# A change to a kernel

A Trainium2 kernel in Tile. Each change is traced through the code before it is run; then its result is given, and at the end why.

## The inputs

From the reference program:

~~~python
D_MODEL = 1024
BATCH = 1
SEQ = 512
DEPTH = 2
N_META = 16
S5_GROUP = 16
S5_GROUPS = D_MODEL // S5_GROUP
S5_STATE = 64
N_HEADS = 16
HEAD_DIM = D_MODEL // N_HEADS
D_FF = ((8 * D_MODEL + 3 * 256 - 1) // (3 * 256)) * 256
Q_BLOCK = 128
N_A_LAYERS = DEPTH // 2
N_B_LAYERS = DEPTH - N_A_LAYERS
RMS_EPS = 1e-6
DT_MIN = 1e-3
DT_MAX = 1e-1
kernel_name = "s5_yoco_stickbreaking_hybrid"
_drawn_inputs = setup_inputs
def setup_inputs(seed: int = 0) -> dict:
    key = jax.random.key(seed)
    ks = jax.random.split(key, 24)
    f32 = jnp.float32
    G, P, C = S5_GROUPS, S5_STATE, S5_GROUP
    HD = N_HEADS * HEAD_DIM
    x = jax.random.normal(ks[0], (BATCH, SEQ, D_MODEL), f32)
    meta_tokens = jax.random.normal(ks[1], (N_META, D_MODEL), f32)
    norm_mix = 1.0 + 0.02 * jax.random.normal(ks[2], (DEPTH, D_MODEL), f32)
    norm_ffn = 1.0 + 0.02 * jax.random.normal(ks[3], (DEPTH, D_MODEL), f32)
    n_idx = jnp.arange(P, dtype=f32)
    s5_a_re = -0.5 + 0.01 * jax.random.normal(ks[4], (N_A_LAYERS, G, P), f32)
    s5_a_im = math.pi * n_idx + 0.01 * jax.random.normal(ks[5], (N_A_LAYERS, G, P), f32)
    s5_log_dt = jax.random.uniform(ks[6], (N_A_LAYERS, G), f32, math.log(DT_MIN), math.log(DT_MAX))
    s5_b_re = jax.random.normal(ks[7], (N_A_LAYERS, G, P, C), f32) * (2 * C) ** -0.5
    s5_b_im = jax.random.normal(ks[8], (N_A_LAYERS, G, P, C), f32) * (2 * C) ** -0.5
    s5_c_re = jax.random.normal(ks[9], (N_A_LAYERS, G, C, P), f32) * P ** -0.5
    s5_c_im = jax.random.normal(ks[10], (N_A_LAYERS, G, C, P), f32) * P ** -0.5
    s5_d = jax.random.normal(ks[11], (N_A_LAYERS, D_MODEL), f32)
    s5_w_glu = jax.random.normal(ks[12], (N_A_LAYERS, D_MODEL, 2 * D_MODEL), f32) * D_MODEL ** -0.5
    norm_kv = 1.0 + 0.02 * jax.random.normal(ks[13], (D_MODEL,), f32)
    w_kv = jax.random.normal(ks[14], (D_MODEL, 2 * HD), f32) * D_MODEL ** -0.5
    w_q = jax.random.normal(ks[15], (N_B_LAYERS, D_MODEL, HD), f32) * D_MODEL ** -0.5
    w_o = jax.random.normal(ks[16], (N_B_LAYERS, HD, D_MODEL), f32) * HD ** -0.5
    w_ffn_in = jax.random.normal(ks[17], (DEPTH, D_MODEL, 2 * D_FF), f32) * D_MODEL ** -0.5
    w_ffn_out = jax.random.normal(ks[18], (DEPTH, D_FF, D_MODEL), f32) * D_FF ** -0.5
    norm_final = 1.0 + 0.02 * jax.random.normal(ks[19], (D_MODEL,), f32)
    return {"x": x, "meta_tokens": meta_tokens, "norm_mix": norm_mix, "norm_ffn": norm_ffn,
            "s5_a_re": s5_a_re, "s5_a_im": s5_a_im, "s5_log_dt": s5_log_dt,
            "s5_b_re": s5_b_re, "s5_b_im": s5_b_im, "s5_c_re": s5_c_re, "s5_c_im": s5_c_im,
            "s5_d": s5_d, "s5_w_glu": s5_w_glu, "norm_kv": norm_kv, "w_kv": w_kv,
            "w_q": w_q, "w_o": w_o, "w_ffn_in": w_ffn_in, "w_ffn_out": w_ffn_out,
            "norm_final": norm_final}
def setup_inputs(seed=0):
    import zlib
    import numpy as np
    out = dict(_drawn_inputs(seed))
    spreads = {}
    factors = {'norm_mix': 5.137,
     'norm_ffn': 2.989,
     's5_a_re': 8.0,
     'norm_kv': 4.878,
     'norm_final': 2.846}
    for name, (base, spread) in spreads.items():
        noise = np.random.default_rng([zlib.crc32(name.encode()), seed]).standard_normal(out[name].shape)
        drawn = base * np.exp(spread * noise) if base else spread * noise
        out[name] = __import__('jax').numpy.asarray(drawn.astype(out[name].dtype))
    for name, factor in factors.items():
        out[name] = (out[name] * factor).astype(out[name].dtype)
    return out
~~~

## The kernel

This version passes the check below. Parts that the changes do not touch are left out, as marked.

~~~python
import math
from contextlib import ExitStack
import numpy as np
import concourse.bass as bass
import concourse.tile as tile
from concourse import mybir
from concourse._compat import with_exitstack
F32 = mybir.dt.float32
F32R = mybir.dt.float32r
BF16 = mybir.dt.bfloat16
I32 = mybir.dt.int32
ACTF = mybir.ActivationFunctionType
ALU = mybir.AluOpType
PSUM = bass.MemoryType.PSUM
DRAM = bass.MemoryType.DRAM
D = 1024
KD = D // 128
NTOK = 528
NREAL = 512
T = 8
NCH = NTOK // T
NG = 64
NPAIR = NG // 2
NST = 64
# ... lines 25 to 30 stand in the diff
FILLS = {3: (3, 3), 4: (5, 4), 5: (4, 4), 6: (5, 5), 7: (2, 3), 8: (2, 4), 9: (2, 5)}
N1F = len(GLU1)
PAIRS = (6, 0, 4, 1, 3, 2, 5, 7)
HD = 64
DFF = 2816
KF = DFF // 128
EPS = 1e-6
# ... lines 38 to 43 stand in the diff
    nc = tc.nc
    pe, dve, act, pool, sp = nc.tensor, nc.vector, nc.scalar, nc.gpsimd, nc.sync
    base = ctx.enter_context(tc.tile_pool(name="base", bufs=1))
    raw_p = ctx.enter_context(tc.tile_pool(name="wraw", bufs=3))
    wh_p = ctx.enter_context(tc.tile_pool(name="wh", bufs=3))
    wl_p = ctx.enter_context(tc.tile_pool(name="wl", bufs=3))
    rs_p = ctx.enter_context(tc.tile_pool(name="rs", bufs=1))
    x_p = ctx.enter_context(tc.tile_pool(name="xs", bufs=1))
    dram = ctx.enter_context(tc.tile_pool(name="dram", bufs=1, space=DRAM))
    h = [base.tile([128, NTOK], F32, tag=f"h{k}", name=f"h{k}") for k in range(KD)]
    gv = base.tile([128, 7, KD], F32, tag="gv", name="gv")
    ident = base.tile([128, 128], F32, tag="ident", name="ident")
# ... lines 56 to 111 stand in the diff
            kk = k0 + k
            if k == split_at and k > 0:
                w_split(state["use"] - 1 + AHEAD)
            terms = list(enumerate(((wh, xh), (wh, xl), (wl, xh))))
            order = [(j, c) for j in terms for c in cols]
            if by_bank and k == 0:
                order.sort(key=lambda t: t[1])
            for (j, (w, x)), (pc, c0, n) in order:
                pe.matmul(ps[pc][:, 0:n], lhsT=w[:, k, :], rhs=x[kk][:, c0:c0 + n],
                          start=(first and k == 0 and j == 0), stop=(last and k == nk - 1 and j == 2))
            yield
    def mm_tile(ps, xh, xl, cols, first=True, last=True):
        for _ in mm_steps([ps[:, 0], ps[:, 1]], xh, xl, cols, first, last):
            pass
    COLS_A = [(0, 0, 264), (1, 264, 264)]
    def x_tiles(n, lo=0, hi=KD, pre="x"):
        a = [x_p.tile([128, n], F32R, tag=f"{pre}h{k}", name=f"xh{k}") for k in range(lo, hi)]
        b = [x_p.tile([128, n], F32R, tag=f"{pre}l{k}", name=f"xl{k}") for k in range(lo, hi)]
        return a, b
    def split_x(k, xh, xl, n, gain):
        if gain is None:
            act.activation(out=xh[k], in_=h[k][:, 0:n], func=ACTF.Copy)
            dve.tensor_tensor(out=xl[k], in0=h[k][:, 0:n], in1=xh[k], op=ALU.subtract)
        else:
# ... lines 136 to 141 stand in the diff
            e.tensor_tensor(out=ssq, in0=h[k][:, 0:n], in1=h[k][:, 0:n], op=ALU.mult)
        else:
            sq = rs_p.tile([128, NTOK], F32, tag="sq", name="sq")
            e.tensor_tensor(out=sq[:, 0:n], in0=h[k][:, 0:n], in1=h[k][:, 0:n], op=ALU.mult)
            e.tensor_tensor(out=ssq, in0=ssq, in1=sq[:, 0:n], op=ALU.add)
    def new_ssq(n):
        t = rs_p.tile([128, NTOK], F32, tag="ssq", name="ssq")
        return t[:, 0:n]
    def make_rstd(ps, ssq, n, tmp, mid=None):
        m = n // 2
# ... lines 152 to 158 stand in the diff
        act.preload_act_table_set("natural_log_exp_and_others")
        act.activation(out=t, in_=v, func=ACTF.Ln)
        act.activation(out=rn, in_=t, func=ACTF.Exp, scale=-0.5)
        if mid:
            mid()
        dve.tensor_tensor(out=t, in0=rn, in1=rn, op=ALU.mult)
        dve.tensor_tensor(out=t, in0=t, in1=v, op=ALU.mult)
        dve.tensor_scalar(out=t, in0=t, scalar1=-0.5, scalar2=1.5, op0=ALU.mult, op1=ALU.add)
        dve.tensor_tensor(out=rn, in0=rn, in1=t, op=ALU.mult)
        return r
    sp.dma_start(out=gv, in_=gvec)
    dve.memset(ones, 1.0)
    dve.memset(epsc, EPS)
    act.preload_act_table_set("trig_and_small")
    with ExitStack() as s5x:
        s5 = s5x.enter_context(tc.tile_pool(name="s5", bufs=1))
        psum = s5x.enter_context(tc.tile_pool(name="psA", bufs=3, space=PSUM))
        pstg = s5x.enter_context(tc.tile_pool(name="psS", bufs=1, space=PSUM))
        def bank2(name):
            return psum.tile([128, 2, 512], F32, tag="b2", name=name)
        def bank1(name):
            return pstg.tile([128, 512], F32, tag=name, name=name)
        ct = s5.tile([128, NPAIR, NCH], F32, tag="ct", name="ct")
        st = s5.tile([128, NPAIR, NCH], F32, tag="st", name="st")
# ... lines 183 to 189 left out
        phx = s5.tile([128, NCH, 24], I32, tag="parts", name="phx")
# ... lines 191 to 194 left out
        io1 = s5x.enter_context(tc.tile_pool(name="io1", bufs=1))
# ... lines 196 to 200 left out
        opd, uu, ett_, oo, stg, vps, ysbs, es, es_b = {}, {}, {}, {}, {}, {}, {}, {}, {}
# ... lines 202 to 211 left out
        def e_stage(o):
# ... lines 213 to 222 left out
            ta = io1.tile([128, 4, n, CH], F32, tag="ta", name="ta")
            tb = io1.tile([128, 4, n, CH], F32, tag="tb", name="tb")
# ... lines 225 to 267 left out
        with tc.tile_pool(name="init", bufs=1) as ini:
# ... lines 269 to 284 left out
                sq = ini.tile([128, 8, NCH], F32, tag=f"sq{j}", name="sq")
# ... lines 286 to 470 left out
        oc = s5x.enter_context(tc.tile_pool(name="oct", bufs=1))
        oc2 = s5x.enter_context(tc.tile_pool(name="oct2", bufs=2))
        oc3 = s5x.enter_context(tc.tile_pool(name="oct3", bufs=3))
# ... lines 474 to 489 left out
            ot = oc3.tile([128, 8, n, CH], F32, tag="ot", name="ot")
            to = oc.tile([128, 8, n, CH], F32, tag="to", name="to")
# ... lines 492 to 570 left out
        def glu1():
            prev = None
            def evac():
                j = len(part)
                if j in (0, 2):
                    t = rs_p.tile([128, 2, 264], F32, tag=("sq", "rstd")[j // 2], name="part")
                elif j < 6:
                    t = x_p.tile([128, 2, 264], F32, tag={1: "sh0", 3: "sl0", 4: "sh1", 5: "sl1"}[j], name="part")
                elif j < 9:
                    if j == 6:
                        big.append(s5.tile([128, 3, 2, 264], F32, tag="parts", name="parts"))
# ... lines 582 to 606 left out
        for i in range(0, KD + 3):
# ... lines 608 to 637 left out
            elif 0 <= b - 1 < KD:
# ... lines 639 to 645 left out
            if inb:
                z_out(b)
            if ina:
                v_mm(a)
            fill(fl[1])
            if i == 2:
# ... lines 652 to 658 stand in the diff
            if j_ == KD - 1:
                pv = [bank1("sb"), bank1("sc")]
                mm_tile(pg, zh, zl, COLS_A)
                act.activation(out=sg, in_=pg[:, :, 0:264], func=ACTF.Sigmoid)
                for _ in mm_steps(pv, zh, zl, COLS_A):
# ... lines 664 to 673 stand in the diff
                mm_tile(pg, zh, zl, COLS_A)
                if 2 * f + 1 < N1F:
                    dve.tensor_tensor(out=part[2 * f + 1], in0=part[2 * f + 1], in1=pg[:, :, 0:264], op=ALU.add)
                    act.activation(out=sg, in_=part[2 * f + 1], func=ACTF.Sigmoid)
                    dve.tensor_tensor(out=part[2 * f], in0=part[2 * f], in1=pv[:, :, 0:264], op=ALU.add)
                    dve.tensor_tensor(out=sg, in0=sg, in1=part[2 * f], op=ALU.mult)
                elif 2 * f < N1F:
                    act.activation(out=sg, in_=pg[:, :, 0:264], func=ACTF.Sigmoid)
                    dve.tensor_tensor(out=part[2 * f], in0=part[2 * f], in1=pv[:, :, 0:264], op=ALU.add)
                    dve.tensor_tensor(out=sg, in0=sg, in1=part[2 * f], op=ALU.mult)
                else:
# ... lines 685 to 754 stand in the diff
        qk = ax.enter_context(tc.tile_pool(name="qk", bufs=2))
        pj = ax.enter_context(tc.tile_pool(name="pj", bufs=3, space=PSUM))
        pz = ax.enter_context(tc.tile_pool(name="pz", bufs=2, space=PSUM))
        pw = ax.enter_context(tc.tile_pool(name="pw", bufs=2, space=PSUM))
        pp = ax.enter_context(tc.tile_pool(name="pp", bufs=1, space=PSUM))
        def bank(pool_, tag):
            return pool_.tile([128, 512], F32, tag=tag, name=tag)
        keep = ac.tile([128, 128], F32, tag="keep", name="keep")
        hide = rs_p.tile([128, NTOK], F32, tag="sq", name="hide")
        sp.dma_start(out=keep, in_=c_mask[0])
        pool.memset(hide[:, 128:512], 0.0)
        sp.dma_start(out=hide[:, 0:128], in_=c_mask[1])
        qlz = [[ac.tile([128, NREAL], F32R, tag=f"qlz{e}{j}", name="qlz") for e in range(2)] for j in range(2)]
        vm = [ac.tile([128, 2, 128], F32R, tag=f"vm{j}", name="vm") for j in range(2)]
# ... lines 769 to 774 left out
        for j in range(1, 4):
            th, tl = (ac.tile([128, 2, NREAL], F32R, tag=f"{t}{j}", name=f"{t}{j}") for t in ("xqh", "xql"))
            xqh += [th[:, k] for k in range(2)]
            xql += [tl[:, k] for k in range(2)]
        of = [ac.tile([128, NREAL], F32, tag=f"of{k}", name=f"of{k}") for k in range(KD)]
        khl, qhh, ql, vhl = {}, {}, {}, {}
        later, now = [], [0]
        rb = []
        def scaled(ps, src_ps):
            dve.tensor_tensor(out=ps[:, 0:264], in0=src_ps[0][:, 0:264], in1=rb[0][:, 0:264], op=ALU.mult)
            dve.tensor_tensor(out=ps[:, 264:528], in0=src_ps[1][:, 0:264], in1=rb[0][:, 264:528], op=ALU.mult)
        def hold(it):
            next(it)
            for _ in it:
                yield
        def split_q(lo, hi):
            for k in range(lo, hi):
                split_x(k, xqh, xql, NREAL, G_MIX1)
        def proj_k(hp):
            ps = [bank(pj, "pj"), bank(pj, "pj")]
            it = hold(mm_steps(ps, kvh, kvl, COLS_A, split_at=5, by_bank=hp > 0))
            if not rb:
                for _ in range(5):
                    next(it)
# ... lines 799 to 805 stand in the diff
            scaled(kf, ps)
            def piece(hh_):
                t = qk.tile([128, NTOK], F32R, tag=f"k{hh_}", name=f"k{hh_}")
                a, b = 64 * hh_, 64 - 64 * hh_
                act.activation(out=t[a:a + 64], in_=kf[a:a + 64], func=ACTF.Copy)
                dve.tensor_tensor(out=t[b:b + 64], in0=kf[a:a + 64], in1=t[a:a + 64], op=ALU.subtract)
                khl[2 * hp + hh_] = t
            for hh_ in range(2):
                later.append((now[0] + (1 + 2 * hh_ if hp else 5), lambda hh_=hh_: piece(hh_)))
            yield
        def proj_q(hp):
            ps = bank(pj, "pj")
            yield from hold(mm_steps([ps], xqh, xql, [(0, 0, NREAL)], split_at=1))
            qf = ac.tile([128, NTOK], F32, tag="kf", name="qf")[:, 0:NREAL]
            dve.scalar_tensor_tensor(out=qf, in0=ps, scalar=0.125, in1=rb[0][:, 0:NREAL], op0=ALU.mult, op1=ALU.mult)
            def piece(hh_):
                th = qk.tile([128, NREAL], F32R, tag=f"qh{hh_}", name=f"qh{hh_}")
# ... lines 823 to 825 left out
                tl = qlz[hp % 2][hh_]
# ... lines 827 to 841 left out
            vf = ac.tile([128, NTOK], F32, tag="kf" if hp else "ob", name="vf")
# ... lines 843 to 865 left out
        def att_z(hd, i):
# ... lines 867 to 874 left out
            ga = ac.tile([128, n], F32, tag=f"ga{i}", name=f"ga{i}")
# ... lines 876 to 883 left out
            elif i == 1:
                scan(0, 400, 1.0)
                last = units.pop((hd, "last"))
# ... lines 887 to 898 left out
        def att_t(hd, gi):
# ... lines 900 to 926 left out
            tl = ac.tile([128, off], F32R, tag=f"wl{gi}", name="wtl")
# ... lines 928 to 930 left out
        def att_pv(hd):
            hp, hh_ = divmod(hd, 2)
            ps = bank(pp, "pv")
            t, m = vhl[hp]
            seq = [(kt, i) for kt in (3, 2, 1, 0, 4) for i in range(1 if kt == 4 else 2)]
# ... lines 936 to 939 left out
            ob = ac.tile([128, NTOK], F32, tag="ob", name="ob")[0:64, 0:NREAL]
            act.activation(out=ob, in_=ps[64:128], func=ACTF.Copy)
            dve.tensor_tensor(out=of[hp][64 * hh_:64 * hh_ + 64], in0=ps[0:64], in1=ob, op=ALU.add)
        def micro(w):
            ev = {}
            def put(hd, zs, ts, pv):
                for i, s_ in enumerate(zs):
                    ev.setdefault(s_, []).append(lambda i=i: att_z(hd, i))
                for g, s_ in enumerate(ts):
                    ev.setdefault(s_, []).append(lambda g=g: att_t(hd, g))
                if pv is not None:
                    ev.setdefault(pv, []).append(lambda: att_pv(hd))
# ... lines 952 to 969 left out
        def o_mm(wd, ps, k):
            wh, wl = wd[0]
            for j, (w, x) in enumerate(((wh, oh), (wh, ol), (wl, oh))):
                pe.matmul(ps, lhsT=w[:, k, :], rhs=x[k], start=(k == 0 and j == 0), stop=(k == KD - 1 and j == 2))
        def o_pre():
            def spare(j):
                return lambda: [ac.tile([128, 8, 128], F32R, tag=f"{t}{j}", name=t) for t in ("xqh", "xql")]
# ... lines 977 to 1000 left out
        for w in range(2 * KD + 2):
            ev = micro(w)
            for s_ in range(12):
                now[0] = 12 * w + s_
                next(steps_it, None)
                while later and later[0][0] <= now[0]:
                    later.pop(0)[1]()
                for e in ev.get(s_, []):
                    e()
        osplit(KD - 1)
        for _ in steps_it:
            pass
        opre.append((w_next(0), bank(pz, "z")))
# ... lines 1014 to 1020 stand in the diff
                o_mm(wd, ps, KD - 1)
                if d < 2:
                    w_split(state["split"])
            else:
# ... lines 1025 to 1070 stand in the diff
                dve.tensor_tensor(out=tt, in0=rr, in1=rr, op=ALU.mult)
                dve.scalar_tensor_tensor(out=tt, in0=tt, scalar=-0.5, in1=vv, op0=ALU.mult, op1=ALU.mult)
# ... lines 1073 to 1079 stand in the diff
        def scale(c, k, r):
            dve.scalar_tensor_tensor(out=fo[k][:, cs(c)], in0=h[k][:, cs(c)], scalar=gv[:, G_FIN, k:k + 1], in1=r, op0=ALU.mult, op1=ALU.mult)
            q = sp if k % 2 else act
            q.dma_start(out=out[k][:, cs(c)], in_=fo[k][:, cs(c)])
        box = {}
        def h1():
            box["rp"] = sums(0)
            box["rr"] = chain(0, box["rp"])
        def h2():
# ... lines 1089 to 1095 stand in the diff
            scale(0, k, box["rb"])
        rr1 = chain(1, rp1)
        for k in range(3, KD):
            scale(0, k, box["rb"])
# ... lines 1100 to 1106 stand in the diff
def _pack(i):
    f = np.float32
    a = {k: np.asarray(v) for k, v in i.items()}
    tok = np.concatenate([a["meta_tokens"], a["x"][0]], 0)
    c = np.ascontiguousarray
    o = {}
    o["xu"] = c(tok.reshape(NCH, T, NG, CH)[:, ::-1].transpose(1, 3, 2, 0).reshape(128, NG, NCH))
    o["xn"] = c(tok[::-1].T.reshape(KD, 128, NTOK).transpose(1, 0, 2))
# ... lines 1115 to 1123 left out
    gu = gp(g0)
    def dup(x, y):
        return np.concatenate([x.transpose(1, 0, 2), y.transpose(1, 0, 2)], 0)
    c1, c2, b2 = dup(cr, cr), dup(ci, ci), dup(br, bi)
# ... lines 1128 to 1141 left out
    def pw(w, order=None):
        kt, n = w.shape[0] // 128, w.shape[1] // 128
# ... lines 1144 to 1158 left out
def kernel(**inputs):
# ... lines 1160 to 1166 left out
    for name in _ORDER:
        arrays[f"in_{name}"] = packed[name]
        args.append(nc.dram_tensor(f"in_{name}", packed[name].shape, _mybir.dt.float32, kind="ExternalInput").ap())
    args.append(nc.dram_tensor("out_0", (KD, 128, NREAL), _mybir.dt.float32, kind="ExternalOutput").ap())
# ... lines 1171 to 1175 left out
~~~

## The check

Each version is built for the chip and then run in the instruction-level simulator with its race detector on. The run must end, and the outputs must be finite and agree with the reference within bounds. A version can fail by a data race, a semaphore race, a deadlock, NaN or inf, wrong values, a read of memory that it has not written, or a refusal by the build. The simulator fills memory that was never written with NaN and refuses most reads of bytes that still belong to an earlier tile. Tile gives a tile its slot at its first write; tiles of one tag take their slots in the order in which the code first writes them, while other ready work may be reordered; a deadlock over slots is found when the kernel is built. The race detector takes semaphore waits and drains, with what follows from them, as order. Queue order serves between TensorE's matmuls and transposes, except in the row-tile case below; on another engine it does not order a compute instruction's write after an earlier compute instruction's read, whatever the distance. It also counts as data races, when nothing orders them, two engines on one PSUM bank and 32-partition quadrant, reads included; two matmuls from different row tiles of one tiling mode into one bank and quadrant; and two Pool instructions in which different Q7 cores both read or both write the same 16 partitions, the cores being counted from each operand's start partition. A wait on an engine's compute instruction covers its earlier compute instructions. Most reads of SBUF or PSUM bytes last written under another tensor's name are refused, padding included.

## Change 1, to the kernel above

~~~diff
--- before.py
+++ after.py
@@ -25,6 +25,21 @@
 CH = 16
 NH = 16
 AHEAD = 2
+BAHEAD = 4
+CHUNKS = ((0, 6), (6, 14), (14, 22))
+WHICH = {1: "A11", 2: "A12", 3: "S4", 4: "A22", 5: "S1", 6: "S2", 7: "S3"}
+XOF = {1: "B11", 2: "B21", 3: "B22", 4: "T4", 5: "T1", 6: "T2", 7: "T3"}
+def products(f0, f1):
+    out = []
+    for f in range(f0, f1):
+        if f == 0:
+            out += [(1, 0), (1, 1), (5, 0), (5, 1)]
+        elif f > 1:
+            out += [(1, f), (5, f)]
+        if f > f0:
+            out += [(3, f - 1), (4, f - 1)]
+        out += [(6, f), (2, f), (7, f)]
+    return out + [(3, f1 - 1), (4, f1 - 1)]
 SQB = 6
 PADW = (T - 1) * CH
 GLU1 = (2, 2, 2, 3, 3, 3, 4, 4, 5, 5, 5, 6, 7)
@@ -38,6 +53,11 @@
 MAGIC = 12582912.0
 G_MIX0, G_FFN0, G_KV, G_MIX1, G_FFN1, G_FIN, G_D = range(7)
 OFF = {0: 0, 1: 128, 2: 256, 3: 384}
+class Off:
+    def __init__(self, d, k0):
+        self.d, self.k0 = d, k0
+    def __getitem__(self, k):
+        return self.d[k - self.k0]
 @with_exitstack
 def trunk_kernel(ctx, tc, xu, xn, prm, octp, gvec, c_id, c_rev, c_i16, c_blk, c_mask,
                  w_glu, w_in0, w_out0, w_kv, w_q, w_o, w_in1, w_out1, out):
@@ -56,56 +76,144 @@
     ones = base.tile([128, 128], F32, tag="ones", name="ones")
     epsc = base.tile([128, 1], F32, tag="epsc", name="epsc")
     steps = []
+    lq, step_of = [], {}
+    def add_d(src, f, k0, nk):
+        lq.append((len(steps), src, f, k0, nk, "w", len(steps)))
+        steps.append(("d", src, f, k0, nk))
     def add_w(src, n, kt):
         for f in range(n):
-            k0 = 0
-            while k0 < kt:
-                nk = min(8, kt - k0)
-                steps.append((src, f, k0, nk))
-                k0 += nk
+            for k0 in range(0, kt, 8):
+                add_d(src, f, k0, min(8, kt - k0))
+    def add_ffn(L, w_in, w_out):
+        seen = set()
+        for f0, f1 in CHUNKS:
+            for m, f in products(f0, f1):
+                if f not in seen:
+                    seen.add(f)
+                    for e in range(2):
+                        home = "w" if f % 2 == 0 or (f == 1 and e == 0) else "gu"[e]
+                        lq.append((("g", "u")[e] + str((L, f)), w_in, 2 * f + e, 0, KD, home, len(steps)))
+                step_of[L, m, f] = len(steps)
+                steps.append(("b", L, m, f))
+            for d in range(KD):
+                add_d(w_out, d, f0, f1 - f0)
     for f in range(N1F):
-        steps.append((w_glu, f, 0, GLU1[f]))
+        add_d(w_glu, f, 0, GLU1[f])
     for f in (2 * p_ + j for p_ in PAIRS for j in ((0, 1) if p_ != PAIRS[-1] else (1, 0))):
         k0 = GLU1[f] if f < N1F else 0
-        steps.append((w_glu, f, k0, KD - k0))
-    add_w(w_in0, 2 * KF, KD)
-    add_w(w_out0, KD, KF)
+        add_d(w_glu, f, k0, KD - k0)
+    add_ffn(0, w_in0, w_out0)
     for hp in range(KD):
         kqv = [(w_kv, hp, 0, KD), (w_q, hp, 0, KD), (w_kv, KD + hp, 0, KD)]
-        steps.extend(kqv if hp else [kqv[0], kqv[2], kqv[1]])
+        for a in (kqv if hp else [kqv[0], kqv[2], kqv[1]]):
+            add_d(*a)
     add_w(w_o, KD, KD)
-    add_w(w_in1, 2 * KF, KD)
-    add_w(w_out1, KD, KF)
+    add_ffn(1, w_in1, w_out1)
     raws, splits, alt = {}, {}, []
     state = {"load": 0, "split": 0, "use": 0}
+    scope, sums, half = {}, {}, []
+    def last_split(key):
+        if isinstance(key, int):
+            return key
+        L, f = eval(key[1:])
+        return step_of[L, 2 if key[0] == "g" else 4, f]
+    homes = {}
+    free_at = []
+    for key, *_, home, first in lq:
+        past = homes.setdefault(home if home == "w" else (home, key.split(",")[0][1:]), [])
+        bufs = {"w": 3, "g": 1, "u": 2}[home]
+        free_at.append(last_split(past[-bufs]) if len(past) >= bufs else -1)
+        past.append(key)
+    def loads_to(i, horizon):
+        while state["load"] < len(lq):
+            key, src, f, k0, nk, home, first = lq[state["load"]]
+            if free_at[state["load"]] >= state["split"] or first > i + horizon:
+                return
+            if home == "w":
+                r = raw_p.tile([128, 8, 128], F32, tag="raw", name=f"raw{state['load']}")
+            else:
+                L = int(key[2])
+                if L not in scope:
+                    return
+                r = scope[L].tile([128, 8, 128], F32, tag=f"raw{home}", name=f"raw{home}", bufs={"g": 1, "u": 2}[home])
+            sp.dma_start(out=r[:, 0:nk, :], in_=src[f, :, k0 * 128:(k0 + nk) * 128].rearrange("p (k m) -> p k m", m=128))
+            raws[key] = r
+            state["load"] += 1
     def w_load(n):
-        while state["load"] <= min(n, len(steps) - 1):
-            i = state["load"]
-            src, f, k0, nk = steps[i]
-            r = raw_p.tile([128, 8, 128], F32, tag="raw", name=f"raw{i}")
-            sp.dma_start(out=r[:, 0:nk, :], in_=src[f, :, k0 * 128:(k0 + nk) * 128].rearrange("p (k m) -> p k m", m=128))
-            raws[i] = r
-            state["load"] += 1
+        loads_to(n, 0)
+    def sum_tile(L, f, tag):
+        if (L, f, tag) == (0, 0, "S1") or (L, f, tag) == (1, 0, "S1"):
+            t = rs_p.tile([128, NTOK], F32, tag="rstd", name="S1")
+            return t[:, 0:512].rearrange("p (k m) -> p k m", m=128)
+        return scope[L].tile([128, 4, 128], F32, tag=tag, name=tag, bufs=2)
+    def make_sum(L, f, tag):
+        g, u = raws[f"g{(L, f)}"], raws[f"u{(L, f)}"]
+        a11, a12, a21, a22 = g[:, 0:4], g[:, 4:8], u[:, 0:4], u[:, 4:8]
+        t = sum_tile(L, f, tag)
+        a, b, op = {"S1": (a21, a22, ALU.add), "S2": (sums.get((L, f, "S1")), a11, ALU.subtract),
+                    "S3": (a11, a21, ALU.subtract), "S4": (a12, sums.get((L, f, "S2")), ALU.subtract)}[tag]
+        pool.tensor_tensor(out=t, in0=a, in1=b, op=op)
+        sums[L, f, tag] = t
+    def all_sums(L, f):
+        for tag in ("S1", "S2", "S3", "S4"):
+            if (L, f, tag) not in sums:
+                make_sum(L, f, tag)
+    def block(L, m, f):
+        g, u = raws.get(f"g{(L, f)}"), raws.get(f"u{(L, f)}")
+        which = WHICH[m]
+        if which in ("A11", "A12"):
+            return None if g is None else g[:, 0:4] if which == "A11" else g[:, 4:8]
+        if which == "A22":
+            return None if u is None else u[:, 4:8]
+        return sums.get((L, f, which))
+    def sums_ahead(i, to):
+        for j in range(max(0, i - 4), min(i + to, len(steps) - 1) + 1):
+            if steps[j][0] == "b" and steps[j][2] == 5 and f"u{(steps[j][1], steps[j][3])}" in raws and steps[j][1] in scope:
+                all_sums(steps[j][1], steps[j][3])
     def w_split(n):
         while state["split"] <= min(n, len(steps) - 1):
             i = state["split"]
-            w_load(i + 2)
-            src, f, k0, nk = steps[i]
-            r = raws.pop(i)[:, 0:nk, :]
-            if alt:
-                wh, wl = alt.pop(0)()
+            if steps[i][0] == "d":
+                loads_to(i, 2)
+                src, f, k0, nk = steps[i][1:]
+                r = raws.pop(i)[:, 0:nk, :]
+                if alt:
+                    wh, wl = alt.pop(0)()
+                else:
+                    wh = wh_p.tile([128, 8, 128], F32R, tag="wh", name=f"wh{i}")
+                    wl = wl_p.tile([128, 8, 128], F32R, tag="wl", name=f"wl{i}")
+                act.activation(out=wh[:, 0:nk, :], in_=r, func=ACTF.Copy)
+                dve.tensor_tensor(out=wl[:, 0:nk, :], in0=r, in1=wh[:, 0:nk, :], op=ALU.subtract)
+                splits[i] = (wh, wl)
             else:
-                wh = wh_p.tile([128, 8, 128], F32R, tag="wh", name=f"wh{i}")
-                wl = wl_p.tile([128, 8, 128], F32R, tag="wl", name=f"wl{i}")
-            act.activation(out=wh[:, 0:nk, :], in_=r, func=ACTF.Copy)
-            dve.tensor_tensor(out=wl[:, 0:nk, :], in0=r, in1=wh[:, 0:nk, :], op=ALU.subtract)
-            splits[i] = (wh, wl)
+                _, L, m, f = steps[i]
+                loads_to(i, 11)
+                sums_ahead(i, 5)
+                r = block(L, m, f)
+                if r is None:
+                    return
+                if half:
+                    wh, wl = half.pop()
+                else:
+                    wh_ = wh_p.tile([128, 8, 128], F32R, tag="wh", name=f"wh{i}")
+                    wl_ = wl_p.tile([128, 8, 128], F32R, tag="wl", name=f"wl{i}")
+                    half.append((wh_[:, 4:8], wl_[:, 4:8]))
+                    wh, wl = wh_[:, 0:4], wl_[:, 0:4]
+                act.activation(out=wh, in_=r, func=ACTF.Copy)
+                dve.tensor_tensor(out=wl, in0=r, in1=wh, op=ALU.subtract)
+                splits[i] = (wh, wl)
             state["split"] += 1
+            loads_to(state["split"], 11 if steps[i][0] == "b" else 2)
     def w_next(ahead=AHEAD):
         i = state["use"]
         w_split(i + ahead)
         state["use"] += 1
-        return splits.pop(i), steps[i][3], steps[i][2]
+        return splits.pop(i), steps[i][4], steps[i][3]
+    def b_next(ahead=BAHEAD):
+        i = state["use"]
+        w_split(i + ahead)
+        state["use"] += 1
+        return splits.pop(i)
     def mm_steps(ps, xh, xl, cols, first=True, last=True, split_at=0, by_bank=False):
         (wh, wl), nk, k0 = w_next(AHEAD if split_at == 0 else AHEAD - 1)
         for k in range(nk):
@@ -136,6 +244,62 @@
             g = gv[:, gain, k:k + 1]
             act.activation(out=xh[k], in_=h[k][:, 0:n], func=ACTF.Copy, scale=g)
             dve.scalar_tensor_tensor(out=xl[k], in0=h[k][:, 0:n], scalar=g, in1=xh[k], op0=ALU.mult, op1=ALU.subtract)
+    def split_g(hi, lo, src, g):
+        act.activation(out=hi, in_=src, func=ACTF.Copy, scale=g)
+        dve.scalar_tensor_tensor(out=lo, in0=src, scalar=g, in1=hi, op0=ALU.mult, op1=ALU.subtract)
+    def split_p(hi, lo, src):
+        act.activation(out=hi, in_=src, func=ACTF.Copy)
+        dve.tensor_tensor(out=lo, in0=src, in1=hi, op=ALU.subtract)
+    class Combos:
+        def __init__(self, n, gain):
+            self.n, self.m, self.gain, self.t, self.c = n, n // 2, gain, {}, {}
+            for i in range(2):
+                self.put("B11", i, f"sh{i}", f"sl{i}")
+        def put(self, name, i, th, tl):
+            a = x_p.tile([128, 2, self.m], F32R, tag=th, name=name + "h")
+            b = x_p.tile([128, 2, self.m], F32R, tag=tl, name=name + "l")
+            for e in range(2):
+                self.c[name, 2 * i + e] = (a[:, e], b[:, e])
+        def main(self):
+            for q, name in enumerate(("T1", "T2", "B21", "T3")):
+                for i in range(2):
+                    self.put(name, i, f"xh{2 * q + i}", f"xl{2 * q + i}")
+        def g(self, k):
+            return gv[:, self.gain, k:k + 1]
+        def h(self, k, e):
+            return h[k][:, e * self.m:(e + 1) * self.m]
+        def stt(self, out, k, e, b):
+            dve.scalar_tensor_tensor(out=out, in0=self.h(k, e), scalar=self.g(k), in1=b, op0=ALU.mult, op1=ALU.subtract)
+        def first(self, j, b1, t1):
+            act.activation(out=b1, in_=h[j][:, 0:self.n], func=ACTF.Copy, scale=self.g(j))
+            self.stt(t1, j, 1, b1[:, 0:self.m])
+            self.t["b", j], self.t["T1", j] = b1, t1
+        def second(self, j, t2, t3):
+            self.stt(t2, j + 4, 1, self.t["T1", j])
+            self.stt(t3, j + 4, 1, self.t["b", j][:, self.m:self.n])
+            self.t["T2", j], self.t["T3", j] = t2, t3
+        def split(self, name, j):
+            if name == "B11":
+                split_g(*self.c[name, j], self.h(j, 0), self.g(j))
+            elif name == "B21":
+                split_g(*self.c[name, j], self.h(j + 4, 0), self.g(j + 4))
+            elif name == "B22":
+                split_g(*self.c[name, j], self.h(j + 4, 1), self.g(j + 4))
+            else:
+                split_p(*self.c[name, j], self.t[name, j])
+        def extras(self, p):
+            for name in ("B22", "T4"):
+                for i in range(2):
+                    a, b = (p.tile([128, 2, self.m], F32R, tag=f"{name}{e}{i}", name=name) for e in range(2))
+                    for e in range(2):
+                        self.c[name, 2 * i + e] = (a[:, e], b[:, e])
+        def fourth(self, j, t):
+            t = t[:, 0:self.m]
+            th, tl = self.c["T2", j]
+            self.stt(t, j + 4, 0, th)
+            dve.tensor_tensor(out=t, in0=t, in1=tl, op=ALU.subtract)
+            self.t["T4", j] = t
+            self.split("T4", j)
     def ssq_add(k, ssq, n, first):
         e = pool
         if first:
@@ -152,7 +316,8 @@
         r = rs_p.tile([128, NTOK], F32, tag="rstd", name="rstd")
         v, t = tmp
         for j in range(2):
-            pe.matmul(ps[j][:, 0:m], lhsT=ones, rhs=ssq[:, j * m:(j + 1) * m], start=True, stop=True)
+            for i, t_ in enumerate(ssq):
+                pe.matmul(ps[j][:, 0:m], lhsT=ones, rhs=t_[:, j * m:(j + 1) * m], start=(i == 0), stop=(i == len(ssq) - 1))
         for j in range(2):
             dve.tensor_scalar(out=v[:, j * m:(j + 1) * m], in0=ps[j][:, 0:m], scalar1=1.0 / D, scalar2=EPS, op0=ALU.mult, op1=ALU.add)
         rn, v, t = r[:, 0:n], v[:, 0:n], t[:, 0:n]
@@ -652,7 +817,6 @@
                 w_split(AHEAD)
         fill(1000)
         ssq = new_ssq(NTOK)
-        xh, xl = x_tiles(NTOK, 0, 2, "s")
         for j_, f in enumerate(PAIRS):
             sg = oc.tile([128, 2, 264], F32, tag=("t1", "t2", "w")[f % 3], name="sg")
             pg = bank2("pg")
@@ -664,10 +828,6 @@
                     pass
                 for j in range(2):
                     dve.tensor_tensor(out=sg[:, j], in0=sg[:, j], in1=pv[j][:, 0:264], op=ALU.mult)
-                xr = x_tiles(NTOK, 2)
-                xh, xl = xh + xr[0], xl + xr[1]
-                for k in range(2, KD - 1):
-                    split_x(k, xh, xl, NTOK, G_FFN0)
             else:
                 pv = bank2("pv")
                 mm_tile(pv, zh, zl, COLS_A)
@@ -685,70 +845,139 @@
                     act.activation(out=sg, in_=pg[:, :, 0:264], func=ACTF.Sigmoid)
                     dve.tensor_tensor(out=sg, in0=sg, in1=pv[:, :, 0:264], op=ALU.mult)
             pool.tensor_tensor(out=h[f], in0=h[f], in1=sg.rearrange("p a b -> p (a b)"), op=ALU.add)
-            ssq_add(f, ssq, NTOK, j_ == 0)
+            if j_ < KD - 1:
+                ssq_add(f, ssq, NTOK, j_ == 0)
             if j_ == KD - 2:
-                for k in range(2):
-                    split_x(k, xh, xl, NTOK, G_FFN0)
-    def ffn(xh, xl, n, cols, ssq, gain_out, ssq_out, xo, extra=None, tail=None):
+                cx = Combos(NTOK, G_FFN0)
+                tm = [s5.tile([128, 5, 264], F32, tag=t, name="tmp") for t in ("ct", "st")]
+                to = [oc3.tile([128, 3, 264], F32, tag="ot", name="tmp") for _ in range(2)]
+                tb = [oc.tile([128, NTOK], F32, tag=f"m{i}", name="tmpb") for i in range(2)]
+                for j in range(4):
+                    cx.split("B11", j)
+                for j in range(4):
+                    b1, t3 = (tm[j].rearrange("p a b -> p (a b)")[:, 0:NTOK], tm[j][:, 2:5]) if j < 2 else (tb[j - 2], to[j - 2])
+                    cx.first(j, b1, t3[:, 0])
+                    cx.t["s", j] = t3
+                for j in range(3):
+                    cx.second(j, cx.t["s", j][:, 1], cx.t["s", j][:, 2])
+                make_sum(0, 0, "S1")
+        sq7 = rs_p.tile([128, NTOK], F32, tag="sq", name="sq7")
+        act.activation(out=sq7, in_=h[KD - 1], func=ACTF.Square)
+        w_split(step_of[0, 5, 0])
+        cx.main()
+        for j in range(4):
+            cx.split("T1", j)
+        cx.second(3, cx.t["s", 3][:, 1], cx.t["s", 3][:, 2])
+        for name in ("T2", "T3"):
+            for j in range(4):
+                cx.split(name, j)
+    def ffn(L, cx, n, cols, ssq, before, gain_out, ssq_out, xo, extra=None, tail=None):
         m = n // 2
         with ExitStack() as fx:
+            fs = fx.enter_context(tc.tile_pool(name="fs", bufs=1))
             hp_ = fx.enter_context(tc.tile_pool(name="hid", bufs=1))
             ft = fx.enter_context(tc.tile_pool(name="ft", bufs=2))
-            psum = [fx.enter_context(tc.tile_pool(name=f"psF{j}", bufs=2, space=PSUM)) for j in range(2)]
-            def bank2(name, j):
-                return psum[j].tile([128, 2, 512], F32, tag="b2", name=name)
-            hh = [hp_.tile([128, n], F32R, tag=f"hh{k}", name=f"hh{k}") for k in range(KF)]
-            hl = [hp_.tile([128, n], F32R, tag=f"hl{k}", name=f"hl{k}") for k in range(KF)]
-            rstd = None
-            for f in range(KF):
-                if len(cols) == 2:
-                    pg, pu = bank2("pg", 0), bank2("pu", 1)
-                    mm_tile(pg, xh, xl, cols)
-                    mm_tile(pu, xh, xl, cols)
-                    ga, ua = pg[:, :, 0:m], pu[:, :, 0:m]
-                    shp = lambda t: t.rearrange("p (a b) -> p a b", a=2)
-                else:
-                    pgu = bank2("pgu", f % 2)
-                    mm_tile(pgu, xh, xl, [(0, 0, n)])
-                    mm_tile(pgu, xh, xl, [(1, 0, n)])
-                    ga, ua = pgu[:, 0, 0:n], pgu[:, 1, 0:n]
-                    shp = lambda t: t
-                if rstd is None:
-                    rp = bank2("rp", 1)
-                    rstd = make_rstd([rp[:, 0], rp[:, 1]], ssq, n, [ft.tile([128, n], F32, tag=x, name=x) for x in ("g", "s")])
-                rv = shp(rstd[:, 0:n])
-                g_ = ft.tile([128, n], F32, tag="g", name="g")
-                s_ = ft.tile([128, n], F32, tag="s", name="s")
-                dve.tensor_tensor(out=shp(g_), in0=ga, in1=rv, op=ALU.mult)
-                act.activation(out=s_, in_=g_, func=ACTF.Silu)
-                pool.tensor_tensor(out=s_, in0=s_, in1=rstd[:, 0:n], op=ALU.mult)
-                dve.tensor_tensor(out=shp(s_), in0=shp(s_), in1=ua, op=ALU.mult)
-                act.activation(out=hh[f], in_=s_, func=ACTF.Copy)
-                dve.tensor_tensor(out=hl[f], in0=s_, in1=hh[f], op=ALU.subtract)
-            for d in range(KD):
-                if tail and d == KD - 1:
-                    tail(bank2, hh, hl)
-                    break
-                ps = bank2("po", d % 2)
-                c = cols
-                mm_tile(ps, hh, hl, c, True, False)
-                mm_tile(ps, hh, hl, c, False, False)
-                mm_tile(ps, hh, hl, c, False, True)
-                if len(cols) == 2:
-                    hv = h[d][:, 0:n].rearrange("p (a b) -> p a b", a=2)
-                    dve.tensor_tensor(out=hv, in0=hv, in1=ps[:, :, 0:m], op=ALU.add)
-                else:
-                    dve.tensor_tensor(out=h[d][:, 0:n], in0=h[d][:, 0:n], in1=ps[:, 0, 0:n], op=ALU.add)
-                if xo is not None:
-                    split_x(d, xo[0], xo[1], n, gain_out)
-                if extra:
-                    extra(d)
-                ssq_add(d, ssq_out, n, d == 0)
-    split_x(KD - 1, xh, xl, NTOK, G_FFN0)
-    ssq2 = new_ssq(NTOK)
-    kvh, kvl = x_tiles(NTOK)
-    xqh, xql = x_tiles(NREAL, 0, 2, "s")
-    ffn(xh, xl, NTOK, COLS_A, ssq, G_KV, ssq2, (kvh, kvl), lambda d: split_x(d, xqh, xql, NREAL, G_MIX1) if d < 2 else None)
+            psum = fx.enter_context(tc.tile_pool(name="psF", bufs=2, space=PSUM))
+            scope[L] = fs
+            def bank(tag):
+                return psum.tile([128, 512], F32, tag=tag, name=tag)
+            cx.extras(fs)
+            def late(q):
+                if q in (1, 2):
+                    for j in (2 * q - 2, 2 * q - 1):
+                        cx.split("B22", j)
+                elif q in (3, 4):
+                    for j in (2 * q - 6, 2 * q - 5):
+                        cx.fourth(j, hp_.tile([128, n], F32, tag=f"hh{j}", name="t4"))
+            st_, rstd = {}, None
+            hh, hl = {}, {}
+            def mm(p, ps, first, last):
+                wh, wl = b_next()
+                for k in range(4):
+                    xh, xl = cx.c[XOF[p], k]
+                    for j, (w, x) in enumerate(((wh, xh), (wh, xl), (wl, xh))):
+                        pe.matmul(ps[:, 0:m], lhsT=w[:, k], rhs=x, start=(first and k == 0 and j == 0),
+                                  stop=(k == 3 and j == 2), skip_group_check=True)
+            def half_tile(tag):
+                return ft.tile([128, m], F32, tag=tag, name=tag)
+            def add(out, a, b):
+                dve.tensor_tensor(out=out, in0=a, in1=b, op=ALU.add)
+            for c, (f0, f1) in enumerate(CHUNKS):
+                for q, (p, f) in enumerate(products(f0, f1)):
+                    s = st_.setdefault(f, {})
+                    tag = {1: "X", 2: "X", 5: "Z", 3: "Z", 6: "Y", 7: "W", 4: "W"}[p]
+                    if p in (1, 5, 6, 7):
+                        s[tag] = bank(tag)
+                    mm(p, s[tag], p in (1, 5, 6, 7), True)
+                    ps = s[tag][:, 0:m]
+                    if c == 0 and q == 0:
+                        before()
+                    if c == 0:
+                        late(q)
+                    if p == 1:
+                        s["m1"] = half_tile("m1")
+                        act.activation(out=s["m1"], in_=ps, func=ACTF.Copy)
+                    elif p == 6:
+                        s["u1"], s["uu"] = half_tile("u1"), ft.tile([128, n], F32, tag="uu", name="uu")
+                        add(s["u1"], ps, s["m1"])
+                        add(s["uu"][:, m:n], s["Z"][:, 0:m], s["u1"])
+                        if rstd is None:
+                            rp = [bank("Y"), bank("W")]
+                            rstd = make_rstd(rp, ssq, n, [ft.tile([128, n], F32, tag=x, name=x) for x in ("g", "s")])
+                    elif p == 2:
+                        s["g"] = ft.tile([128, n], F32, tag="g", name="g")
+                        dve.tensor_tensor(out=s["g"][:, 0:m], in0=ps, in1=rstd[:, 0:m], op=ALU.mult)
+                    elif p == 7:
+                        add(s["uu"][:, m:n], ps, s["uu"][:, m:n])
+                    elif p == 3:
+                        g_ = s["g"]
+                        add(g_[:, m:n], ps, s["u1"])
+                        dve.tensor_tensor(out=g_[:, m:n], in0=g_[:, m:n], in1=rstd[:, m:n], op=ALU.mult)
+                        s["s"] = ft.tile([128, n], F32, tag="s", name="s")
+                        act.activation(out=s["s"], in_=g_, func=ACTF.Silu)
+                        pool.tensor_tensor(out=s["s"], in0=s["s"], in1=rstd[:, 0:n], op=ALU.mult)
+                    elif p == 4:
+                        add(s["uu"][:, 0:m], ps, s["u1"])
+                        i = f - f0
+                        hh[i] = hp_.tile([128, n], F32R, tag=f"hh{i}", name=f"hh{i}")
+                        hl[i] = hp_.tile([128, n], F32R, tag=f"hl{i}", name=f"hl{i}")
+                        dve.tensor_tensor(out=s["s"], in0=s["s"], in1=s["uu"], op=ALU.mult)
+                        act.activation(out=hh[i], in_=s["s"], func=ACTF.Copy)
+                        dve.tensor_tensor(out=hl[i], in0=s["s"], in1=hh[i], op=ALU.subtract)
+                        st_.pop(f)
+                last = c == len(CHUNKS) - 1
+                for d in range(KD):
+                    if last and tail and d == KD - 1:
+                        tail(bank, hh, hl, f1 - f0)
+                        break
+                    ps = [bank(t) for t in ("XY", "ZW")[d % 2][0:len(cols)]]
+                    for _ in mm_steps(ps, Off(hh, f0), Off(hl, f0), cols):
+                        pass
+                    for pc, c0, nn in cols:
+                        dve.tensor_tensor(out=h[d][:, c0:c0 + nn], in0=h[d][:, c0:c0 + nn], in1=ps[pc][:, 0:nn], op=ALU.add)
+                    if not last:
+                        continue
+                    if xo is not None:
+                        split_x(d, xo()[0], xo()[1], n, gain_out)
+                    if extra:
+                        extra(d)
+                    ssq_add(d, ssq_out(), n, d == 0)
+    lazy = {}
+    def once(name, make):
+        def get():
+            if name not in lazy:
+                lazy[name] = make()
+            return lazy[name]
+        return get
+    def b21(cx):
+        def go():
+            for j in range(4):
+                cx.split("B21", j)
+        return go
+    xkv, xq = once("kv", lambda: x_tiles(NTOK)), once("q", lambda: x_tiles(NREAL, 0, 2, "s"))
+    get2 = once("ssq2", lambda: new_ssq(NTOK))
+    ffn(0, cx, NTOK, COLS_A, [ssq, sq7], b21(cx), G_KV, get2, xkv, lambda d: split_x(d, xq()[0], xq()[1], NREAL, G_MIX1) if d < 2 else None)
+    (kvh, kvl), (xqh, xql), ssq2 = xkv(), xq(), get2()
     ssq3 = new_ssq(NREAL)
     with ExitStack() as ax:
         ac = ax.enter_context(tc.tile_pool(name="ac", bufs=1))
@@ -799,7 +1028,7 @@
                     yield
                 split_q(2, 6)
                 rp = [bank(pw, "w"), bank(pw, "w")]
-                rb.append(make_rstd(rp, ssq2, NTOK, [ac.tile([128, NTOK], F32, tag=x, name=x) for x in ("kf", "ob")], lambda: split_q(6, KD)))
+                rb.append(make_rstd(rp, [ssq2], NTOK, [ac.tile([128, NTOK], F32, tag=x, name=x) for x in ("kf", "ob")], lambda: split_q(6, KD)))
                 act.preload_act_table_set("sigmoid_and_others")
             yield from it
             kf = ac.tile([128, NTOK], F32, tag="kf", name="kf")
@@ -1014,7 +1243,10 @@
         for k in range(KD - 1):
             o_mm(*opre[4], k)
         o_mm(*opre[3], 6)
-        x2h, x2l = x_tiles(NREAL, 0, 2, "s")
+        cx = Combos(NREAL, G_FFN1)
+        tb = [ac.tile([128, NREAL], F32, tag=t, name="tmpb") for t in ("ga0", "kf", "ob", "wh0")]
+        ta = [ac.tile([128, 2, 256], F32, tag=t, name="tmpa") for t in ("wl0", "qlz00", "qlz01", "qlz10")]
+        tt = [ac.tile([128, 256], F32, tag=t, name="tmpt") for t in ("ga1", "ga2", "wh2", "wl2")]
         for d in range(KD):
             if d < 5:
                 wd, ps = opre[d]
@@ -1025,46 +1257,57 @@
                 wd, ps = w_next(), bank(pj, "pj") if d < KD - 1 else bank(pw, "w")
                 for k in range(KD):
                     o_mm(wd, ps, k)
-            if d == KD - 1:
-                xr = x_tiles(NREAL, 2)
-                x2h, x2l = x2h + xr[0], x2l + xr[1]
-                for k in range(2, KD - 1):
-                    split_x(k, x2h, x2l, NREAL, G_FFN1)
             dve.tensor_tensor(out=h[d][:, 0:NREAL], in0=h[d][:, 0:NREAL], in1=ps, op=ALU.add)
-            ssq_add(d, ssq3, NREAL, d == 0)
-            if d < 2 or d == KD - 1:
-                split_x(d, x2h, x2l, NREAL, G_FFN1)
-    ssq4 = new_ssq(NREAL)
+            if d < KD - 1:
+                ssq_add(d, ssq3, NREAL, d == 0)
+            else:
+                sq7 = rs_p.tile([128, NTOK], F32, tag="sq", name="sq7")[:, 0:NREAL]
+                act.activation(out=sq7, in_=h[d][:, 0:NREAL], func=ACTF.Square)
+                make_sum(1, 0, "S1")
+                w_split(step_of[1, 5, 0])
+                cx.main()
+                for j in range(4):
+                    cx.split("T1", j)
+            if d < 4:
+                cx.split("B11", d)
+                cx.first(d, tb[d], ta[d][:, 0])
+            else:
+                cx.second(d - 4, ta[d - 4][:, 1], tt[d - 4])
+        for name in ("T2", "T3"):
+            for j in range(4):
+                cx.split(name, j)
+    get4 = once("ssq4", lambda: new_ssq(NREAL))
     HN = NREAL // 2
-    def tail(bank2, hh, hl):
+    def tail(bank, hh, hl, nk):
         d = KD - 1
         fo = [x_p.tile([128, NREAL], F32, tag=f"xh{k}", name=f"fo{k}") for k in range(KD)]
-        parts = [w_next() for _ in range(3)]
-        seq = [(wd, k, k0 + k) for wd, nk, k0 in parts for k in range(nk)]
-        banks = [bank2("po", j) for j in range(2)]
+        wd = w_next()[0]
+        seq = [(wd, k, k) for k in range(nk)]
+        banks = [bank("X"), bank("Z")]
+        ssq4 = get4()
         sq7 = x_p.tile([128, NREAL], F32, tag="xl0", name="sq7")
         sml = x_p.tile([128, 16], F32, tag="xl2", name="sml")
         def cs(c):
             return slice(c * HN, c * HN + HN)
         def half(c, hooks):
-            ps = banks[c][:, 0, 0:HN]
+            ps = banks[c][:, 0:HN]
             for i, ((wh, wl), k, kk) in enumerate(seq):
                 for fn in hooks.get(i, ()):
                     fn()
                 for j, (w, x) in enumerate(((wh, hh), (wh, hl), (wl, hh))):
-                    pe.matmul(ps, lhsT=w[:, k, :], rhs=x[kk][:, cs(c)], start=(i == 0 and j == 0), stop=(i == KF - 1 and j == 2))
+                    pe.matmul(ps, lhsT=w[:, k, :], rhs=x[kk][:, cs(c)], start=(i == 0 and j == 0), stop=(i == nk - 1 and j == 2))
         def add_sq(c):
-            dve.tensor_tensor(out=h[d][:, cs(c)], in0=h[d][:, cs(c)], in1=banks[c][:, 0, 0:HN], op=ALU.add)
+            dve.tensor_tensor(out=h[d][:, cs(c)], in0=h[d][:, cs(c)], in1=banks[c][:, 0:HN], op=ALU.add)
             act.activation(out=sq7[:, cs(c)], in_=h[d][:, cs(c)], func=ACTF.Square)
         def sums(c):
-            rp = bank2("rp", c)
+            rp = bank("YW"[c])
             for j in range(2):
                 for q, t in enumerate((ssq4, sq7)):
-                    pe.matmul(rp[:, 0, j:j + 1], lhsT=t[:, c * HN + 128 * j:c * HN + 128 * j + 128], rhs=ones[:, 0:1], start=(q == 0), stop=(q == 1))
+                    pe.matmul(rp[:, j:j + 1], lhsT=t[:, c * HN + 128 * j:c * HN + 128 * j + 128], rhs=ones[:, 0:1], start=(q == 0), stop=(q == 1))
             return rp
         def chain(c, rp):
             vv, tt, rr = (sml[:, 6 * c + 2 * j:6 * c + 2 * j + 2] for j in range(3))
-            dve.tensor_scalar(out=vv, in0=rp[:, 0, 0:2], scalar1=1.0 / D, scalar2=EPS, op0=ALU.mult, op1=ALU.add)
+            dve.tensor_scalar(out=vv, in0=rp[:, 0:2], scalar1=1.0 / D, scalar2=EPS, op0=ALU.mult, op1=ALU.add)
             dve.tensor_scalar(out=tt.bitcast(I32), in0=vv.bitcast(I32), scalar1=1, scalar2=None, op0=ALU.logical_shift_right)
             dve.tensor_scalar(out=rr.bitcast(I32), in0=tt.bitcast(I32), scalar1=-1.0, scalar2=float(0x5F3759DF), op0=ALU.mult, op1=ALU.add)
             for _ in range(3):
@@ -1073,7 +1316,7 @@
                 dve.scalar_tensor_tensor(out=rr, in0=tt, scalar=1.5, in1=rr, op0=ALU.add, op1=ALU.mult)
             return rr
         def spread(c, rr, rp):
-            rb = rp[:, 1, 0:HN]
+            rb = bank("XZ"[c])[:, 0:HN]
             for j in range(2):
                 pe.matmul(rb[:, 128 * j:128 * j + 128], lhsT=rr[:, j:j + 1].to_broadcast([128, 128]), rhs=ident, start=True, stop=True)
             return rb
@@ -1089,7 +1332,7 @@
             box["rb"] = spread(0, box["rr"], box["rp"])
         half(0, {})
         add_sq(0)
-        half(1, {8: (h1,), 20: (h2,)})
+        half(1, {3: (h1,), 7: (h2,)})
         add_sq(1)
         rp1 = sums(1)
         for k in range(3):
@@ -1100,7 +1343,7 @@
         rb1 = spread(1, rr1, rp1)
         for k in range(KD):
             scale(1, k, rb1)
-    ffn(x2h, x2l, NREAL, [(0, 0, NREAL)], ssq3, None, ssq4, None, tail=tail)
+    ffn(1, cx, NREAL, [(0, 0, NREAL)], [ssq3, sq7], b21(cx), None, get4, None, tail=tail)
 def _build(tc, *args):
     with tc.manual_schedule():
         trunk_kernel(tc, *args)
~~~

### Trace

1. Hunks in order.
 - Constants: `BAHEAD = 4`, `CHUNKS`, `products`, `Off`. They set the order and indices of the FFN steps.
 - Weight stream: `lq`, `free_at`, `loads_to`, the sum tiles S1..S4, `half`, `b_next`. They touch pools `wraw`, `wh`, `wl` (3 slots each), tag `rstd`, and a per-layer pool `fs`.
 - `Combos`: tags `sh*`, `sl*`, `xh*`, `xl*`, plus B22 and T4 tiles in `fs`.
 - `make_rstd` takes a list of sums.
 - GLU end: scratch under `ct`, `st`, `ot`, `m0`, `m1`; `sq7` in tag `sq`.
 - `ffn`: PSUM tags X, Y, Z, W with two banks each; `hh`/`hl` indexed 0..7 within a chunk.
 - Attention end: the same for layer 1, with `ac` scratch.
 - `tail`: one weight step, banks X/Z and Y/W, hooks at 3 and 7.

2. Is the seven-product algebra right? The blocks are A11, A12 (gate) and A21, A22 (up). `first` gives T1 = B12-B11, and `second` gives T2 = B22-T1 and T3 = B22-B12. `fourth` computes B21 - T2h - T2l, which is the negated T4, so P4 is added. X holds P1+P2. `u1` is P6+P1. `uu[m:n]` gets P5+u1, then P7. Z after product 3 holds P5+P3. W holds P7+P4. The four outputs are C11, C12, C21 and C22. This closes.

3. PSUM: 4 tags x 2 slots is 8 banks. For chunk 0 the products begin (1,0),(1,1),(5,0),(5,1),(6,0),(2,0),(7,0),(3,0),(4,0). Z of f=2 is opened at (5,2), after the reads following (3,0). X of f=2 is opened after (2,0). `rp` takes the second Y slot and the first W slot before (7,0) opens W. Does product 2 accumulate properly? It uses `start=False` over the same columns that product 1 wrote, so the written-bits are set and it adds. Closed.

4. Loads at the GLU end. The GLU has 13 + 16 = 29 steps, 0..28. At `j_ == 6` step 26 calls `w_split(28)`, after which `split` is 29 and `loads_to(29, 2)` runs. `g(0, 0)` needs `split` above 26, `u(0, 0)` above 27, `g(0, 1)` above 28, and all three load. `u(0, 1)` has home "u" and returns because `L not in scope`. `make_sum(0, 0, "S1")` therefore finds its key. S1 takes tag `rstd`; its earlier `part` holder belongs to f=1, consumed at `j_ == 3`. Closed.

5. FFN numbering: 29 (1,0), 30 (1,1), 31 (5,0), 32 (5,1), 33 (6,0), 34 (2,0), 35 (7,0), 36 (3,0), 37 (4,0). The first `b_next` has i=29 and calls `w_split(33)`. Step 32 loads `u(0, 1)` and makes the remaining sums for f=0 and f=1. Two block steps share one `wh` tile through `half`: (29,30), (31,32), (33,34). That fills three slots. At i=31, step 35 needs a fourth tile; (29,30) has already been read by matmuls written earlier. At i=33, tile (37,38) replaces (31,32) in the same manner. In this steady state four ahead is legal because two steps cost one tile.

6. Sum slots (2 each): f=2's sums are reached at i=38, after S4 of f=0 was split at 36. f=3's step 5 is 49, reached from i=44, after S4 of f=1 at 43. Closed. B22 is ready at q=1,2 and read at q=7. B21 is split after q=0 and read at q=5. T4 is ready at q=4 and read at q=8.

7. Now the end of chunk 0. It has 6 x 7 = 42 block steps, 29..70. The last are 66 (6,5), 67 (2,5), 68 (7,5), 69 (3,5), 70 (4,5). Steps 71..78 are the eight `w_out` steps, kind "d". In `w_split` a "d" step takes a whole tile: `wh = wh_p.tile([128, 8, 128], F32R, tag="wh", ...)`. Is four ahead still within three slots?
 - i=67: `w_split(71)`. Tiles (67,68), (69,70), 71. Three slots, legal.
 - i=68: `w_split(72)`. Tile 72 needs the slot of (67,68), whose matmul for 68 is written after this call.
 - i=69: `w_split(73)`. Tile 73 needs the slot of (69,70), whose matmul 70 comes later.
 - i=70: `w_split(74)`. Tile 74 needs the slot of 71, 72 or 73, none of which has been read by a matmul yet.

8. Could something stop the splitting before 74? The "d" branch has no early return; only a block with `r is None` returns. The raw loads are permitted: the "w" list ends `g(0, 2), u(0, 2), g(0, 4), u(0, 4), 71, ...`, so 74 waits for step 71's split, already done. `alt` is consulted first, but its printed consumer setup is the attention `spare` tiles, later than this FFN. Nothing printed fills it here. The split does reach 74.

9. Are the waits for 72 and 73 circular? Matmul 68 needs a W slot whose earlier read was written before it, and its own weights. Matmul 70 needs the DVE read of W after product 7, written at i=68, before the split of 73. Neither needs later ACT or DVE work, so with per-engine order these two only stall.

10. Tile 74 is different. ACT's `act.activation(out=wh[:, 0:nk, :], in_=r, func=ACTF.Copy)` for 74 waits for the release of a slot, the earliest being 71's. That release needs every matmul of step 71, `mm_steps(ps, Off(hh, f0), Off(hl, f0), cols)`, with nk=6 and hence `hh[5]` and `hl[5]`. Those are written in the `p == 4` arm for f=5, after `mm(...)` and thus after `b_next` for i=70: `act.activation(out=hh[i], in_=s["s"], func=ACTF.Copy)`. ACT holds split 74 in front of it. The Trainium skill's PSUM page states that the ScalarE and VectorE queues are strict FIFO, so ACT cannot pass it. The cycle is ACT split 74 -> release of 71 -> matmul 71 -> `hh[5]` on ACT, behind split 74.

11. Could the builder move `hh[5]` ahead? The kernel is built under `with tc.manual_schedule():`, and its hand-paced calls (`later`, `split_at`) indicate that written order is kept. A scheduler that moved ready work past the blocked split would escape; that is the remaining uncertainty. The old stream used `AHEAD = 2`, at most tiles i, i+1, i+2, and never had this cycle. The same pattern recurs at the end of the chunks of 56 block steps, also even in count.

12. Remaining places. The d-to-b transition uses `AHEAD` 2: at i=78 tiles 78 and (79,80), fine. `Off` maps kk=f0+k to k. `tail` has nk=8, so hooks at 3 and 7 are reached. The `fs` pool adds about 12 + 16 + 17 KiB, while `hh`/`hl` shrink from 44 to 16 tiles of 2112 bytes, so space in the FFN falls. Sizes of `m0`, `m1` and `ot` rest on lines left out.

13. Weighing: algebra, banks, sums and loads close. The one fault found is the over-deep lookahead where block steps give way to whole-tile steps, at step 74 of the first chunk. It is met when slots are assigned, before any values exist. The forecast is a deadlock over `wh` slots.

Verdict before the run: it deadlocks (chance of passing: 22 in 100).

### Result

The version deadlocked.

~~~text
DeadlockException: Deadlock detected!
Tile raw47_3432 (needed by I-3433, InstDMACopy from kernel.py::139) is waiting for a slot of tag 'raw' of pool 'wraw' (bufs=3); all of that tag's slots are held by raw44_3369, raw45_3390, raw46_3409.
Tile wh74_3428 (needed by I-3430, InstActivation from kernel.py::185) is waiting for a slot of tag 'wh' of pool 'wh' (bufs=3); all of that tag's slots are held by wh71_3365, wh72_3386, wh73_3405.
If the tiles on a line above must be live at the same time, raise bufs= for their tag or give some of them another tag.
  line 1414, in kernel: with _tile.TileContext(nc) as tc:
~~~

## Trying a fix

Steps 7 to 10 found this fault. wh74_3428 is split 74, asked for at i=70 while wh71_3365, wh72_3386 and wh73_3405 are unread; raw47_3432 carries step 77 and waits behind raw44_3369, which is step 74's input. The repair must charge a "d" step one whole tile.

~~~diff
--- before.py
+++ after.py
@@ -212,4 +212,5 @@
     def b_next(ahead=BAHEAD):
         i = state["use"]
+        ahead -= sum(s[0] == "d" for s in steps[i:i + ahead + 1]) // 2
         w_split(i + ahead)
         state["use"] += 1
~~~

With the cap, i=67 and 68 reach 71, and i=69 and 70 reach 72; `mm_steps` at 71 then reaches 73. No more than three tiles are unread at any split. The other chunks have 56 block steps, so pairs end evenly there too. Loads only follow later splits, and no space is added. The remaining risk is a second fault, in values, space or another slot, which the deadlock kept from showing. Chance of passing: 77 in 100.

The patched version passed the check.

The pass confirms that capping the lookahead in `b_next` removes the deadlock and that no second fault was hidden for this check; the patched version was not run on a chip. The patch gives up some lookahead before each chunk's end: splits 72, 73 and 74 are asked for one step later or more. All six chunk ends go through `b_next`, so no other place needs mending.

## Why change 1 failed

The deciding rule comes from the code and the message: a tile needs a free slot at its first write, and here the writes keep their written order under `tc.manual_schedule()`. Before the change every step took a whole tile and `AHEAD = 2` asked for at most three, the number of `wh` slots. `BAHEAD = 4` fits the same slots only while two steps share a tile.

On a chip. The build stops while the instructions are being ordered, so no program exists and nothing reaches a chip.

The trace in hindsight. The forecast was right. Steps 7, 8 and 10 decided it, and they hold. The message names the waiting tile and the three holders that they give. Step 9's claim that 72 and 73 "only stall" is borne out, since both hold slots in the message. Step 11 left open whether the builder could reorder; the result settles that for this build. The recurrence in the 56-step chunks was never seen to fail: the first chunk stopped the build, and the patched version caps those ends too. Step 8 (`alt`) and step 12 (sizes) rested partly on left-out lines. Step 10 leaned on a hardware queue rule for a build-time order; step 11's `manual_schedule` is the firmer ground.

To carry over. When a prefetch distance counts steps but slots hold tiles, recount the live tiles where half-tile steps give way to whole-tile steps. Then check whether the blocked split stands, on its in-order engine, ahead of a write that the oldest tile's readers need.
